# A change to a kernel

A Trainium2 kernel in raw Bass. Each change is traced through the code before it is run; then its result is given, and at the end why.

## The inputs

From the reference program:

~~~python
D_MODEL = 1024
BATCH = 1
SEQ = 512
DEPTH = 1
DEC_BATCH = 8
DEC_SEQ = 16
PAST_LEN = 128
CHUNK = 64
Q_BLOCK = 128
N_MIXERS = 2
SB_HEADS = 16
SB_HEAD_DIM = D_MODEL // SB_HEADS
RW_HEAD_DIM = 64
RW_HEADS = D_MODEL // RW_HEAD_DIM
DECAY_LORA = 64
AAA_LORA = 64
GATE_LORA = 160
N_EXPERTS = 16
N_GROUPS = 4
EXPERTS_PER_GROUP = N_EXPERTS // N_GROUPS
TOP_K = 2
D_EXPERT = 512
NORM_EPS = 1e-6
LNX_EPS = 64e-5
kernel_name = 'hybrid_stickbreak_rwkv7_grouped_moe_stream_step'
_drawn_inputs = setup_inputs
def setup_inputs(seed: int = 0) -> dict:
    key = jax.random.key(seed)
    ks = iter(jax.random.split(key, 48))
    f32 = jnp.float32
    nrm = lambda shape, scale: jax.random.normal(next(ks), shape, f32) * scale
    D = D_MODEL
    return {
        'x_prompt': nrm((BATCH, SEQ, D), 1.0),
        'x_sample': nrm((DEC_BATCH, DEC_SEQ, D), 1.0),
        'cache_sb_k': nrm((DEC_BATCH, PAST_LEN, SB_HEADS, SB_HEAD_DIM), 1.0),
        'cache_sb_v': nrm((DEC_BATCH, PAST_LEN, SB_HEADS, SB_HEAD_DIM), 1.0),
        'state_rw_wkv': nrm((DEC_BATCH, RW_HEADS, RW_HEAD_DIM, RW_HEAD_DIM), 0.5),
        'state_rw_shift': nrm((DEC_BATCH, 1, D), 1.0),
        'c_prompt': nrm((BATCH, D), 1.0),
        'c_sample': nrm((DEC_BATCH, D), 1.0),
        'ada_w': nrm((DEPTH, D, 6 * D), 0.5 * D ** -0.5),
        'ada_b': nrm((DEPTH, 6 * D), 0.02),
        'norm_mix_g': 1.0 + nrm((DEPTH, D), 0.02),
        'norm_ffn_g': 1.0 + nrm((DEPTH, D), 0.02),
        'final_norm_g': 1.0 + nrm((D,), 0.02),
        'sb_w_qkv': nrm((D, 3 * D), D ** -0.5),
        'sb_w_o': nrm((D, D), D ** -0.5),
        'rw_mu': jax.random.uniform(next(ks), (6, D), f32, 0.0, 1.0),
        'rw_w_r': nrm((D, D), D ** -0.5),
        'rw_w_k': nrm((D, D), D ** -0.5),
        'rw_w_v': nrm((D, D), D ** -0.5),
        'rw_w0': jax.random.uniform(next(ks), (D,), f32, -5.0, 0.0),
        'rw_w1': nrm((D, DECAY_LORA), D ** -0.5),
        'rw_w2': nrm((DECAY_LORA, D), 0.5 * DECAY_LORA ** -0.5),
        'rw_a0': nrm((D,), 0.3),
        'rw_a1': nrm((D, AAA_LORA), D ** -0.5),
        'rw_a2': nrm((AAA_LORA, D), 0.5 * AAA_LORA ** -0.5),
        'rw_g1': nrm((D, GATE_LORA), D ** -0.5),
        'rw_g2': nrm((GATE_LORA, D), GATE_LORA ** -0.5),
        'rw_k_k': 0.85 + nrm((D,), 0.02),
        'rw_k_a': 1.0 + nrm((D,), 0.02),
        'rw_r_k': nrm((RW_HEADS, RW_HEAD_DIM), 0.1),
        'rw_lnx_g': 1.0 + nrm((D,), 0.02),
        'rw_lnx_b': nrm((D,), 0.02),
        'rw_w_o': nrm((D, D), D ** -0.5),
        'router_w': nrm((D, N_EXPERTS), D ** -0.5),
        'router_bias': nrm((N_EXPERTS,), 0.01),
        'exp_w_gate': nrm((DEPTH, N_EXPERTS, D, D_EXPERT), D ** -0.5),
        'exp_w_up': nrm((DEPTH, N_EXPERTS, D, D_EXPERT), D ** -0.5),
        'exp_w_down': nrm((DEPTH, N_EXPERTS, D_EXPERT, D), D_EXPERT ** -0.5),
    }
def setup_inputs(seed=0):
    import zlib
    import numpy as np
    out = dict(_drawn_inputs(seed))
    spreads = {}
    factors = {'norm_mix_g': 3.01, 'final_norm_g': 2.883}
    for name, (base, spread) in spreads.items():
        noise = np.random.default_rng([zlib.crc32(name.encode()), seed]).standard_normal(out[name].shape)
        drawn = base * np.exp(spread * noise) if base else spread * noise
        out[name] = __import__('jax').numpy.asarray(drawn.astype(out[name].dtype))
    for name, factor in factors.items():
        out[name] = (out[name] * factor).astype(out[name].dtype)
    return out
~~~

## The kernel

This version passes the check below. Parts that the changes do not touch are left out, as marked.

~~~python
from contextlib import ExitStack
import concourse.bass as bass
from concourse import mybir
F32 = mybir.dt.float32
I32 = mybir.dt.int32
BF16 = mybir.dt.bfloat16
F32R = mybir.dt.float32r
ALU = mybir.AluOpType
ACT = mybir.ActivationFunctionType
AX_X = mybir.AxisListType.X
P = 128
D = 1024
KD = D // P
SEQ = 512
NS = 8
SS = 16
NSAM = NS * SS
PAST = 128
TOK = SEQ + NSAM
NT = TOK // P
NTP = SEQ // P
NC = 1 + NS
H = 16
HD = 64
NPAIR = H // 2
CW = 32
NG4 = P // CW
ADW = 512
BIAS_ROW = CW - 1
NE = 16
NGRP = 4
EPG = NE // NGRP
# ... lines 33 to 38 stand in the diff
        build(nc, io, ctx)
def build(nc, io, ctx):
    def sb(name, shape, dt=F32, c=ctx):
        return c.enter_context(nc.sbuf_tensor(name, shape, dt))
    def next_place():
        return -(-nc.sbuf_base // 32) * 32
    def sem(name):
        return ctx.enter_context(nc.semaphore(name))
    x_tok = sb("x_tok", [P, NT, D])
    h_T_at = next_place()
    h_T = sb("h_T", [P, KD, TOK])
    ident = sb("ident", [P, P])
# ... lines 51 to 62 left out
    phase_a = ExitStack()
    o_T_at = next_place()
    o_T = sb("o_T", [P, NPAIR, TOK], c=phase_a)
# ... lines 66 to 68 left out
    ada_w = sb("ada_w", [P, 3, KD, ADW], c=phase_a)
# ... lines 70 to 74 left out
    o_hi = nc.alloc_sbuf_tensor_at("o_hi", [P, NPAIR, TOK], F32R, offset=w_pair_at, align_bytes=32)
    wo_lo = nc.alloc_sbuf_tensor_at("wo_lo", [P, NPAIR, D], F32R, offset=ada_w_at + 4 * KD * ADW, align_bytes=32)
    wo_hi = nc.alloc_sbuf_tensor_at("wo_hi", [P, NPAIR, D // 2], F32R, offset=ada_w_at, align_bytes=32)
# ... lines 78 to 80 left out
    past_v = sb("past_v", [P, NS, P], c=phase_a)
    past_kT_at = next_place()
    past_kT = sb("past_kT", [P, NS, P], c=phase_a)
    q_T = sb("q_T", [P, TOK], c=phase_a)
    k_T = sb("k_T", [P, TOK], c=phase_a)
# ... lines 86 to 122 stand in the diff
    MAX_SLOTS = NE + 2 * TOK // P - 1
    exp_w = sb("exp_w", [P, 2, 3 * 4096])
    gate2 = sb("gate2", [P, 2, D])
# ... lines 126 to 154 left out
    base = sb("base", [P, NE])
# ... lines 156 to 185 left out
    UK = KD // RING
# ... lines 187 to 218 left out
    def zero_rows(n):
        return zeros[:, :].unsqueeze(1).to_broadcast([P, 2 * n, D // 2])
    z = ctx.enter_context(nc.psum_tensor("z", [P, ZC], F32))
    fill_ps = ctx.enter_context(nc.psum_tensor("fill_ps", [P, 2, 512], F32))
# ... lines 223 to 233 stand in the diff
    cv_v = io["cache_sb_v"].rearrange("s k h d -> k s (h d)")
    wo_v = io["sb_w_o"].rearrange("(k p) n -> p k n", p=P)
    xp_v = io["x_prompt"].rearrange("b (t p) d -> p (b t) d", p=P)
# ... lines 237 to 243 left out
    c_loaded = sem("c_loaded")
    x_loaded = sem("x_loaded")
    ada_loaded = [sem(f"ada_loaded{i}") for i in range(4)]
# ... lines 247 to 253 stand in the diff
    small_dve = sem("small_dve")
    small_act = sem("small_act")
    silu_sig = sem("silu_sig")
# ... lines 257 to 270 left out
    mod_T_mm = sem("mod_T_mm")
    ada_mm = sem("ada_mm")
    ada_kept = sem("ada_kept")
# ... lines 274 to 295 stand in the diff
    exp_loaded = [sem(f"{c}_loaded") for c in ("gate", "up", "down")]
    x_slot_loaded = sem("x_slot_loaded")
# ... lines 298 to 310 left out
    o_hi_ready = sem("o_hi_ready")
    o_lo_ready = sem("o_lo_ready")
    wo_hi_ready = sem("wo_hi_ready")
# ... lines 314 to 407 left out
        first = next_of(0)
# ... lines 409 to 422 left out
        before = next_of(m, -1)
        sp.wait_ge(lo_ready, units_before(m) + 2 * RING + KS)
        sp.nop(nofuse=True)
        sp.wait_ge(exp_loaded[2], 16 * (m + 1))
        sp.nop(nofuse=True)
        load_down(sp, *before, range(0, KS), exp_loaded[2])
        sp.wait_ge(down_ready, m)
        sp.nop(nofuse=True)
        load_down(sp, *before, range(KS, KF), last_down_loaded)
        sp.wait_ge(x_slot_loaded, 16 * m)
        sp.nop(nofuse=True)
# ... lines 434 to 445 left out
        more = {} if cond is None else {"cond": cond}
        dst = exp_w[:, bass.ds(b, 1), i * 4096:(i + 1) * 4096].rearrange("p b (k f) -> p b k f", f=(FE, FE, D)[i])
        src = io[("exp_w_gate", "exp_w_up", "exp_w_down")[i]][0].rearrange("e (p k) f -> p e k f", p=P)
        sp.dma_start(dst, src[:, bass.ds(e, 1)], **more).then_inc(exp_loaded[i], 16)
    def load_down(sp, e, cond, ks, done):
        dst = exp_w[:, bass.ds(e % 2, 1), 8192 + ks[0] * D:8192 + ks[0] * D + len(ks) * D].rearrange("p b (k f) -> p b k f", f=D)
        src = io["exp_w_down"][0].rearrange("e (p k) f -> p e k f", p=P)
# ... lines 453 to 466 left out
    def phase_b_pool(pool):
# ... lines 468 to 476 left out
        pool.affine_select(out=before_b[:, :], in_=before_b[:, :], compare_op=ALU.is_gt, fill=0.0, base=0,
                           pattern=[[1, P]], channel_multiplier=-1).then_inc(consts_b, 1)
# ... lines 479 to 501 left out
        for i, first in enumerate((-2.0 * P, -1.0 * P, -2.0 * P - 1.0)):
# ... lines 503 to 527 left out
        pool.nop(nofuse=True)
        pool.wait_ge(y_slot_stored, 16 * (m + 1))
        pool.nop(nofuse=True)
# ... lines 531 to 537 left out
        pool.nop(nofuse=True)
        pool.wait_ge(y_slot_stored, 16 * (m + 2))
        pool.nop(nofuse=True)
        gather_early(TILES[2:])
        for t in TILES:
            pool.indirect_dma_start(out=late_y[:, t, :], out_offset=None, in_=slots_out[:, :],
                                    in_offset=bass.IndirectOffsetOnAxis(ap=fetch_i[:, t, 1:2], axis=0)
                                    ).then_inc(gathered[t], 16)
    def rms(act, src, dst, done, count):
        act.activation(sq_tmp[:, :], src, ACT.Square, accum_out=dst).then_inc(sq_ready, 1)
# ... lines 548 to 553 stand in the diff
        for k in range(NPAIR):
            if k < NPAIR - 1:
# ... lines 556 to 558 left out
            act.activation(wo_hi[:, k, :], w_o[:, k, D // 2:D], ACT.Copy).then_inc(wo_hi_ready, 1)
        last = NT - 1
# ... lines 561 to 707 left out
    def rest_of_wo(dve, c, k):
        cols = slice(c * D // 2, (c + 1) * D // 2)
        dve.wait_ge(wo_hi_ready, c * NPAIR + k + 1)
        dve.tensor_tensor(wo_lo[:, k, cols], w_o[:, k, cols], wo_hi[:, k, :].bitcast(F32),
                          ALU.subtract).then_inc(wo_lo_ready, 1)
# ... lines 713 to 725 left out
        cols = slice(c * D // 2, (c + 1) * D // 2)
# ... lines 727 to 974 left out
    def project_out(pe, q, ks=range(NPAIR)):
        def acc(lhsT, rhs, start=False, stop=False):
            return pe.matmul(proj_ps(q), lhsT, rhs, start=start, stop=stop, skip_group_check=True)
        c, t = divmod(q, NT)
        if 2 <= q < 4:
            pe.wait_ge(rows_kept_act, 2)
        elif 4 <= q < 6:
            pe.wait_ge(rows_kept, 4)
        elif q >= 6:
            pe.wait_ge(proj_kept, q - 3)
        toks = slice(t * P, (t + 1) * P)
        for k in ks:
            if t == 0:
                pe.wait_ge(wo_lo_ready, c * NPAIR + k + 1)
                if c == 0:
                    pe.wait_ge(o_lo_ready, k + 1)
            acc(o_hi[:, k, toks], wo_hi[:, k, :], start=(k == 0))
            acc(o_hi[:, k, toks], wo_lo[:, k, 512 * c:512 * c + 512])
            mm = acc(o_lo[:, k, toks], wo_hi[:, k, :], stop=(k == NPAIR - 1))
            if q == NT - 1 and k < NPAIR - 1:
                mm.then_inc(wo_used, 1)
        if NPAIR - 1 in ks:
            mm.then_inc(proj_ready, 1)
# ... lines 998 to 1004 left out
    def phase_b_pe(pe):
        def acc(out, lhsT, rhs, start=False, stop=False):
            return pe.matmul(out, lhsT, rhs, start=start, stop=stop, skip_group_check=True)
        def spread(r):
            kind, part = r // 2, r % 2
            for c in range(2):
# ... lines 1011 to 1015 left out
                else:
                    mm = acc(out, sel_tok_r[:, part, :].bitcast(F32), mod_rows[:, j, :], start=True, stop=True)
            mm.then_inc(rows_mm, 1)
        pe.wait_ge(ada_kept, 4 + NPAIR)
        pe.wait_ge(bias_loaded, 16)
# ... lines 1021 to 1027 stand in the diff
        spread(3)
        project_out(pe, 0, range(NPAIR - 2, NPAIR))
        project_out(pe, 1, range(NPAIR - 2, NPAIR))
# ... lines 1031 to 1034 left out
        def turn_h2(u, ks=range(KD)):
# ... lines 1036 to 1219 left out
    FILLS = 9
# ... lines 1221 to 1225 left out
    def _(sp):
# ... lines 1227 to 1243 left out
        def store_pair(p):
            sp.wait_ge(fill_kept, (p + 1) * FILLS)
            c = bass.ds(p * P, P)
            sp.dma_start(kp_v[:, :, c], k_tok[:, 0:NTP, :]).then_inc(kv_stored, 16)
            sp.dma_start(vp_v[:, :, c], v_tok[:, 0:NTP, :]).then_inc(kv_stored, 16)
            sp.dma_start(ks_v[:, c], k_tok[:, NTP, :]).then_inc(kv_stored, 16)
            sp.dma_start(vs_v[:, c], v_tok[:, NTP, :]).then_inc(kv_stored, 16)
        load_pair(0, True)
        sp.dma_start(past_v[:, :, :], cv_v[:, :, 0:P]).then_inc(past_v_loaded, 16)
        sp.wait_ge(ada_mm, 1)
# ... lines 1254 to 1276 stand in the diff
    def _(pool):
# ... lines 1278 to 1293 stand in the diff
                               base=-CW * g, pattern=[[-1, NC]], channel_multiplier=1).then_inc(consts_set, 1)
            pool.affine_select(out=sel_tok[:, 0, :], in_=sel_tok[:, 0, :], compare_op=ALU.not_equal, fill=1.0,
                               base=-CW * g, pattern=[[0, P]], channel_multiplier=1).then_inc(consts_set, 1)
            pool.affine_select(out=sel_tok[:, 1, :], in_=sel_tok[:, 1, :], compare_op=ALU.not_equal, fill=1.0,
                               base=-CW * g - 1, pattern=[[-1, NS], [0, SS]],
                               channel_multiplier=1).then_inc(consts_set, 1)
# ... lines 1300 to 1326 stand in the diff
        act.wait_ge(c_loaded, 80)
        act.activation(c_tmp[0:NC, :], c_rows[0:NC, :], ACT.Sigmoid).then_inc(silu_sig, 1)
# ... lines 1329 to 1341 left out
        act.wait_ge(ada_mm, 3)
        split_w(0, [0])
        for k in range(KD):
            act.wait_ge(hT_ready, k + 1)
            act.activation(h_hi[:, k, 0:SEQ], h_T[:, k, 0:SEQ], ACT.Copy).then_inc(h_hi_ready, 1)
        split_w(0, [1, 2])
# ... lines 1348 to 1383 stand in the diff
            act.wait_ge(o_ready, p + 1)
            act.activation(o_T[:, bass.ds(p, 1), 0:SEQ], zb(0).unsqueeze(1), ACT.Copy)
            act.activation(o_T[:, bass.ds(p, 1), SEQ:TOK], zb(1, 0, P).unsqueeze(1), ACT.Copy).then_inc(o_kept, 1)
            if split:
                split_w(p + 2)
            if last:
                for k in (NPAIR - 2, NPAIR - 1):
                    act.wait_ge(o_kept, k + 2)
                    act.activation(o_hi[:, k, :], o_T[:, k, :], ACT.Copy).then_inc(o_hi_ready, 1)
# ... lines 1393 to 1398 left out
    def _(dve):
        dve.wait_ge(silu_sig, 1)
        dve.tensor_tensor(c_rows[0:NC, :], c_rows[0:NC, :], c_tmp[0:NC, :], ALU.mult).then_inc(silu_ready, 1)
        dve.wait_ge(setup_T, 1)
        dve.wait_ge(consts_set, 8)
        dve.tensor_copy(c_T[:, :, 0:NC], fill_ps[:, 0, 0:KD * NC].rearrange("p (k c) -> p k c", c=NC)).then_inc(setup_T_used, 1)
# ... lines 1405 to 1412 stand in the diff
            dve.wait_ge(ada_mm, j + 1)
            dve.tensor_copy(mod_rows[:, j, :], fill_ps[:, 1, :]).then_inc(ada_kept, 1)
        dve.wait_ge(mod_T_mm, 1)
        dve.tensor_tensor(mod_T[:, :, :], fill_ps[:, 0, 0:2 * KD * NC].rearrange("p (k c) -> p k c", c=NC),
                          ada_bT[:, 0:2 * KD].unsqueeze(2).to_broadcast([P, 2 * KD, NC]), ALU.add).then_inc(small_dve, 1)
# ... lines 1418 to 1438 left out
        def keep(p, f):
            dve.wait_ge(fill_ready, p * FILLS + fill_place(f) + 1)
            src = zb(4) if f == 8 else fill_ps[:, f % 2, :]
            blocks = src.rearrange("p (s k) -> p s k", k=P)
            if f == 0:
                ins = dve.tensor_scalar(q_T[:, 0:SEQ], src, SCALE, None, ALU.mult)
            elif f == 1:
                ins = dve.tensor_copy(k_T[:, 0:SEQ], src)
            elif f == 2:
                ins = dve.tensor_copy(v_T[:, :], src)
            elif f == 3:
                ins = dve.tensor_copy(qkv_s[:, :, :], blocks[:, 0:3])
            elif f < 6:
                ins = dve.tensor_copy(past_kT[:, 4 * (f - 4):4 * (f - 4) + 4, :], blocks)
            elif f == 6:
                dve.tensor_copy(k_tok[:, NTP, :], qkv_s[:, 1, :])
                ins = dve.tensor_copy(k_tok[:, 0:NTP, :], blocks)
            elif f == 7:
                dve.tensor_copy(v_tok[:, NTP, :], qkv_s[:, 2, :])
# ... lines 1458 to 1463 stand in the diff
        for a in range(2):
            ks = slice(4 * a, 4 * a + 4)
            hs = h_T[:, ks, SEQ:TOK]
            dve.wait_ge(xsT_ready, KD + 1 + a)
            for k in range(4 * a, 4 * a + 4):
                hv = h_T[:, k, SEQ:TOK].rearrange("p (s q) -> p s q", q=SS)
                src = zb(2 + a, 128 * (k % 4), 128 * (k % 4) + 128).rearrange("p (s q) -> p s q", q=SS)
# ... lines 1471 to 1478 left out
        dve.tensor_tensor(h_lo[:, :, SEQ:TOK], h_T[:, :, SEQ:TOK], h_hi[:, :, SEQ:TOK].bitcast(F32),
                          ALU.subtract).then_inc(h_lo_ready, 1)
        def keep_slice(p, src):
            dve.wait_ge(ada_mm, p + 5)
            dve.tensor_copy(mod_rows[:, bass.ds(p, 1), :], src.unsqueeze(1)).then_inc(ada_kept, 1)
# ... lines 1484 to 1552 stand in the diff
                split_w(p + 2)
        for f in (1, 2, 3, 4, 5, *LATE_FILLS):
            keep(0, f)
        dve.tensor_copy(zero_f[:, :], eps1[:, :]).then_inc(o_kept, 1)
        split_w(1)
        dve.wait_ge(consts_set, 11 + 3 * NG4)
# ... lines 1559 to 1565 stand in the diff
    def _(pe):
        def ada_slice(src, out):
            for k in range(KD):
                g = k % NG4
                mm = pe.matmul(out[CW * g:CW * g + CW, :], c_T[:, k, :], src[:, k, :],
                               start=(k < NG4), stop=(k >= NG4), skip_group_check=True)
            return mm
# ... lines 1573 to 1604 left out
        def project(p, f, first=False):
            out = fill_ps[:, f % 2, :]
            if f == 0 and not first:
                pe.wait_ge(fill_kept, p * FILLS - 1)
            elif f == 1 and not first:
                pe.wait_ge(fill_kept, p * FILLS)
# ... lines 1611 to 1617 stand in the diff
            if f < 3:
                pe.wait_ge(wp_lo_ready, 3 * p + f + 1)
                for k in range(KD):
                    if first and f == 0:
# ... lines 1622 to 1637 left out
            elif f < 8:
                src = (k_T, v_T)[f - 6]
# ... lines 1640 to 1642 left out
            mm.then_inc(fill_ready, 1)
        def acc(out, lhsT, rhs, start=False, stop=False):
# ... lines 1645 to 1738 stand in the diff
            transposes([xs[NTP][:, k * P:(k + 1) * P] for k in range(4 * a, 4 * a + 4)],
                       zb(2 + a)).then_inc(xsT_ready, 1)
        for f in (1, 2, 3, 4, 5, *LATE_FILLS):
# ... lines 1742 to 1748 stand in the diff
        "norm_mix_g", "norm_ffn_g", "final_norm_g", "sb_w_qkv", "sb_w_o", "router_w", "router_bias",
        "exp_w_gate", "exp_w_up", "exp_w_down"]
_OUTS = {"y_prompt": (1, SEQ, D), "y_sample": (NS, SS, D), "k_prompt": (1, SEQ, H, HD), "v_prompt": (1, SEQ, H, HD),
         "k_sample": (NS, SS, H, HD), "v_sample": (NS, SS, H, HD)}
def kernel(**inputs):
# ... lines 1754 to 1758 left out
    for name in _INS:
        a = _np.ascontiguousarray(inputs[name])
        arrays[f"in_{name}"] = a
        io[name] = nc.dram_tensor(f"in_{name}", a.shape, mybir.dt.from_np(a.dtype), kind="ExternalInput").ap()
    for name, shape in _OUTS.items():
        io[name] = nc.dram_tensor(f"out_{name}", shape, F32, kind="ExternalOutput").ap()
# ... lines 1765 to 1768 left out
~~~

## The check

Each version is built for the chip and then run in the instruction-level simulator with its race detector on. The run must end, and the outputs must be finite and agree with the reference within bounds. A version can fail by a data race, a semaphore race, a deadlock, NaN or inf, wrong values, a read of memory that it has not written, or a refusal by the build. The simulator fills memory that was never written with NaN and refuses most reads of bytes that still belong to an earlier tile.

## Change 1, to the kernel above

~~~diff
--- before.py
+++ after.py
@@ -33,6 +33,7 @@
 FE = 512
 KF = FE // P
 EPS = 1e-6
+HIDDEN = -1e30
 SCALE = HD ** -0.5
 def stream_step(nc, io):
     with ExitStack() as ctx:
@@ -86,37 +87,27 @@
     v_T_at = next_place()
     v_T = sb("v_T", [P, SEQ], c=phase_a)
     qkv_s = sb("qkv_s", [P, 3, P], c=phase_a)
-    sb("sums_end", [P, P], c=phase_a)
     k_tok = sb("k_tok", [P, NT, P], c=phase_a)
     v_tok = sb("v_tok", [P, NT, P], c=phase_a)
-    ntri_at = next_place()
-    ntri = sb("ntri", [P, P], c=phase_a)
-    ntri_r = nc.alloc_sbuf_tensor_at("ntri_r", [P, P], F32R, offset=ntri_at, align_bytes=32)
-    nones_at = next_place()
-    nones = sb("nones", [P, P], c=phase_a)
-    nones_r = nc.alloc_sbuf_tensor_at("nones_r", [P, P], F32R, offset=nones_at, align_bytes=32)
+    hidden = sb("hidden", [P, 4, P], BF16, c=phase_a)
+    ident_b = sb("ident_b", [P, P], BF16, c=phase_a)
+    q_eo = sb("q_eo", [P, 2, P], c=phase_a)
     zeros = sb("zeros", [P, D // 2], c=phase_a)
     c_T = sb("c_T", [P, KD, CW], c=phase_a)
     ZC = 6 * 512
     ZH = ZC // 2
-    SELF = 2048 + 256
-    PAST_AT = SELF + P
     ew_at = next_place()
     ew_t = sb("ew_t", [P, ZC], c=phase_a)
-    ew_sp = sb("ew_sp", [P, ZC], c=phase_a)
+    ew_a = sb("ew_a", [P, ZC], c=phase_a)
     ew_w = sb("ew_w", [P, ZC], c=phase_a)
-    sp_hi = nc.alloc_sbuf_tensor_at("sp_hi", [P, ZC], F32R, offset=ew_at, align_bytes=32)
-    sp_lo = nc.alloc_sbuf_tensor_at("sp_lo", [P, ZC], F32R, offset=ew_at + 8 * ZC, align_bytes=32)
     rows_lo = nc.alloc_sbuf_tensor_at("rows_lo", [P, 6, ADW], F32R, offset=mod_rows_at, align_bytes=32)
     rows_hi = nc.alloc_sbuf_tensor_at("rows_hi", [P, 6, ADW], F32R, offset=ew_at, align_bytes=32)
-    sp_sums = nc.alloc_sbuf_tensor_at("sp_sums", [P, 2, 4 * P], F32, offset=v_T_at, align_bytes=32)
-    sums_lo = nc.alloc_sbuf_tensor_at("sums_lo", [P, 2, 4 * P], F32R, offset=v_T_at, align_bytes=32)
-    sums_hi = nc.alloc_sbuf_tensor_at("sums_hi", [P, 2, 4 * P], F32R, offset=past_kT_at, align_bytes=32)
+    ada_w11 = nc.alloc_sbuf_tensor_at("ada_w11", [P, KD, ADW], F32, offset=h_T_at, align_bytes=32)
     ada_w3 = nc.alloc_sbuf_tensor_at("ada_w3", [P, KD, ADW], F32, offset=ew_at + 4 * (ZC + 2 * D), align_bytes=32)
     c_rows = mod_rows[:, 6:8, :].rearrange("p a n -> p (a n)")
     c_tmp = mod_rows[:, 4:6, :].rearrange("p a n -> p (a n)")
     in_rows = v_T[0:64, 0:P]
-    xs = [ew_t[:, 0:1024], ew_t[:, 1024:2048], ew_t[:, 2048:3072], ew_sp[:, 0:1024], ew_sp[:, 1024:2048]]
+    xs = [ew_t[:, 0:1024], ew_t[:, 1024:2048], ew_t[:, 2048:3072], ew_a[:, 0:1024], ew_a[:, 1024:2048]]
     x_sq = o_T[:, :, :].rearrange("p k n -> p (k n)")[:, 0:D]
     w_o = ada_w[:, 1:3, :, :].rearrange("p a k n -> p (a k n)").rearrange("p (k n) -> p k n", n=D)
     phase_a.close()
@@ -223,11 +214,15 @@
     turned_pick = z[:, 2048:2048 + NT * P]
     def zb(b, a=0, e=512):
         return z[:, 512 * b + a:512 * b + e]
-    def blocks_of(buf, first, step, n):
-        lo = first - first % step
-        return buf[:, lo:lo + step * n].rearrange("p (n c) -> p n c", c=step)[:, :, first % step:first % step + P]
-    def two_of(buf, first, step):
-        return bass.AP(tensor=buf, offset=first, ap=[[ZC, P], [step, 2], [1, P]])
+    def backwards(buf, first, n):
+        return bass.AP(tensor=buf, offset=first + n - 1, ap=[[ZC, P], [-1, n]])
+    Q_ROWS = (896, 0, 512, 1024)
+    PAST_ROWS = 256
+    SEGMENTS = ((1024, 512), (512, 384), (896, P), (0, 256), (256, 256))
+    K_ROWS = (0, 512, 1024, 896)
+    SELF_T, PAST_T = 1280, 1408
+    TURNS = tuple((K_ROWS[kb] + P * (qt - kb), Q_ROWS[qt] + P * kb) for kb in range(NTP) for qt in range(kb, NTP)) \
+        + ((SELF_T, PAST_ROWS + P), (PAST_T, PAST_ROWS))
     ada_v = io["ada_w"].rearrange("o (k p) n -> p (o k) n", p=P)
     qkv_v = io["sb_w_qkv"].rearrange("(k p) n -> p k n", p=P)
     ck_v = io["cache_sb_k"].rearrange("s k h d -> k s (h d)")
@@ -247,7 +242,7 @@
     wqkv_loaded = [sem(f"w{c}_loaded") for c in "qkv"]
     past_k_loaded = sem("past_k_loaded")
     past_v_loaded = sem("past_v_loaded")
-    wo_loaded = sem("wo_loaded")
+    wo_loaded = [sem(f"wo{c}_loaded") for c in range(2)]
     kv_stored = sem("kv_stored")
     y_stored = sem("y_stored")
     consts_set = sem("consts_set")
@@ -274,22 +269,16 @@
     z_ready = sem("z_ready")
     fill_ready = sem("fill_ready")
     fill_kept = sem("fill_kept")
-    abs_ready = sem("abs_ready")
-    exp_ready = sem("exp_ready")
-    ln_ready = sem("ln_ready")
-    sp_ready = sem("sp_ready")
-    sp_masked = sem("sp_masked")
-    keep_sum = sem("keep_sum")
-    sp_hi_ready = sem("sp_hi_ready")
-    sp_lo_ready = sem("sp_lo_ready")
-    sums_ready = sem("sums_ready")
-    sums_hi_ready = sem("sums_hi_ready")
-    sums_lo_ready = sem("sums_lo_ready")
-    tri_ready = sem("tri_ready")
+    ada11_loaded = sem("ada11_loaded")
+    hidden_set = sem("hidden_set")
+    left_ready = sem("left_ready")
+    take_ready = sem("take_ready")
+    scanned = sem("scanned")
+    ident_b_ready = sem("ident_b_ready")
     sel_ready = sem("sel_ready")
-    logw_ready = sem("logw_ready")
     w_ready = sem("w_ready")
-    w_masked = sem("w_masked")
+    wT_mm = sem("wT_mm")
+    wT_kept = sem("wT_kept")
     o_ready = sem("o_ready")
     o_kept = sem("o_kept")
     rows_loaded = sem("rows_loaded")
@@ -548,6 +537,7 @@
         act.wait_ge(sq_ready, count)
         act.activation(dst, dst, ACT.Sqrt, scale=1.0 / D, bias=eps1[:, 0:1]).then_inc(done, 1)
     def phase_b_act(act):
+        act.wait_ge(wo_loaded[1], 16)
         for r, dst in ((1, gate1), (3, shift2)):
             act.wait_ge(rows_mm, r + 1)
             act.activation(dst[:, 1, :], pair_ps(r), ACT.Copy).then_inc(rows_kept_act, 1)
@@ -1021,7 +1011,8 @@
         pe.wait_ge(sel_ready, 1)
         spread(0)
         spread(1)
-        project_out(pe, 1, range(3, NPAIR - 2))
+        project_out(pe, 0, range(4, NPAIR - 2))
+        project_out(pe, 1, range(NPAIR - 2))
         pe.wait_ge(o_kept, 1 + NPAIR)
         spread(2)
         pe.wait_ge(rows_kept, 1)
@@ -1254,23 +1245,25 @@
         sp.dma_start(ada_w[:, 0], ada_v[:, :, 4 * ADW:5 * ADW]).then_inc(ada_loaded[0], 16)
         sp.dma_start(slots_out_z[:, 0:2, :], zero_rows(1)).then_inc(y_slot_stored, 16)
         load_pair(1, False)
-        def serve_pair(p, more, w_o_too=False):
+        def serve_pair(p, more, last_loads=False):
             sp.dma_start(slots_in_z[:, bass.ds(p * 2 * ZIN, 2 * ZIN), :], zero_rows(ZIN)).then_inc(zeros_stored, 16)
             sp.dma_start(slots_out_z[:, bass.ds(p * 2 * ZOUT + 2, 2 * ZOUT), :], zero_rows(ZOUT)).then_inc(zeros_stored, 16)
             store_pair(p)
             if more:
                 load_pair(p + 2, False)
+            if last_loads:
+                sp.wait_ge(fill_ready, (NPAIR - 1) * FILLS + 4)
+                sp.dma_start(w_o[:, :, 0:D // 2], wo_v[:, :, 0:D // 2]).then_inc(wo_loaded[0], 16)
+                sp.dma_start(ada_w11[:, :, :], ada_v[:, :, 11 * ADW:12 * ADW]).then_inc(ada11_loaded, 16)
+                sp.dma_start(w_o[:, :, D // 2:D], wo_v[:, :, D // 2:D]).then_inc(wo_loaded[1], 16)
             sp.wait_ge(o_ready, p + 1)
             sp.dma_start(past_v[:, :, :], cv_v[:, :, bass.ds((p + 1) * P, P)]).then_inc(past_v_loaded, 16)
-            if w_o_too:
-                sp.wait_ge(fill_ready, NPAIR * FILLS)
-                sp.dma_start(w_o[:, 0:NPAIR // 2], wo_v[:, 0:NPAIR // 2]).then_inc(wo_loaded, 16)
-            sp.wait_ge(ada_mm, p + 5)
-            sp.dma_start(ada_w[:, 0], ada_v[:, :, bass.ds((p + 5) * ADW, ADW)]).then_inc(ada_loaded[0], 16)
+            if not last_loads:
+                sp.wait_ge(ada_mm, p + 5)
+                sp.dma_start(ada_w[:, 0], ada_v[:, :, bass.ds((p + 5) * ADW, ADW)]).then_inc(ada_loaded[0], 16)
         with sp.Fori(0, NPAIR - 2) as p:
             serve_pair(p, True)
-        serve_pair(NPAIR - 2, False, w_o_too=True)
-        sp.dma_start(w_o[:, NPAIR // 2:NPAIR], wo_v[:, NPAIR // 2:NPAIR]).then_inc(wo_loaded, 16)
+        serve_pair(NPAIR - 2, False, last_loads=True)
         store_pair(NPAIR - 1)
         phase_b_sync(sp)
     @block.gpsimd
@@ -1278,16 +1271,16 @@
         pool.memset(ident[:, :], 0.0).then_inc(consts_set, 1)
         pool.memset(sum_sel[:, :], 0.0).then_inc(consts_set, 1)
         pool.memset(sel_tok[:, :, :], 0.0).then_inc(consts_set, 1)
-        pool.memset(ntri[:, :], -1.0).then_inc(consts_set, 1)
-        pool.memset(nones[:, :], -1.0).then_inc(consts_set, 1)
+        pool.memset(hidden[:, :, :], 0.0).then_inc(consts_set, 1)
+        pool.memset(q_eo[:, :, :], 0.0).then_inc(consts_set, 1)
         pool.memset(eps1[:, :], EPS).then_inc(consts_set, 1)
         pool.memset(zeros[:, :], 0.0).then_inc(consts_set, 1)
         pool.memset(c_T[:, :, :], 0.0).then_inc(consts_set, 1)
         pool.wait_ge(consts_set, 8)
         pool.affine_select(out=ident[:, :], in_=ident[:, :], compare_op=ALU.not_equal, fill=1.0, base=0,
                            pattern=[[-1, P]], channel_multiplier=1).then_inc(consts_set, 1)
-        pool.affine_select(out=ntri[:, :], in_=ntri[:, :], compare_op=ALU.is_ge, fill=0.0, base=0,
-                           pattern=[[-1, P]], channel_multiplier=1).then_inc(consts_set, 1)
+        pool.affine_select(out=hidden[:, 0:2, :], in_=hidden[:, 0:2, :], compare_op=ALU.is_gt, fill=HIDDEN, base=0,
+                           pattern=[[0, 2], [-1, P]], channel_multiplier=1).then_inc(consts_set, 1)
         for g in range(NG4):
             pool.wait_ge(consts_set, 10 + 3 * g)
             pool.affine_select(out=sum_sel[:, :], in_=sum_sel[:, :], compare_op=ALU.not_equal, fill=1.0,
@@ -1300,27 +1293,14 @@
         pool.wait_ge(consts_set, 10 + 3 * NG4)
         pool.affine_select(out=sel_tok[:, :, :], in_=sel_tok[:, :, :], compare_op=ALU.not_equal, fill=1.0,
                            base=-BIAS_ROW, pattern=[[0, 2], [0, P]], channel_multiplier=1).then_inc(consts_set, 1)
-        def causal(buf, half):
-            for first, step, n in (((0, 512, 3), (1408, 512, 1)), ((1536, 384, 2), (2048, 256, 4)))[half]:
-                v = buf[:, first:first + P] if n == 1 else blocks_of(buf, first, step, n)
-                last = pool.affine_select(out=v, in_=v, compare_op=ALU.is_gt, fill=0.0, base=0,
-                                          pattern=[[0, n], [1, P]] if n > 1 else [[1, P]], channel_multiplier=-1)
-            return last
-        def mask(buf, ready, done, p):
-            pool.wait_ge(ready, 2 * p + 1)
-            pool.nop(nofuse=True)
-            causal(buf, 0).then_inc(done, 1)
-            pool.wait_ge(ready, 2 * p + 2)
-            pool.nop(nofuse=True)
-            causal(buf, 1).then_inc(done, 1)
-            pool.wait_ge(done, 3 * p + 2)
-            pool.nop(nofuse=True)
-            v = blocks_of(buf, SELF, 512, 2).rearrange("p a (s q) -> p a s q", s=NS)
-            pool.affine_select(out=v, in_=v, compare_op=ALU.is_ge, fill=0.0, base=0,
-                               pattern=[[0, 2], [-SS, NS], [0, SS]], channel_multiplier=1).then_inc(done, 1)
-        with pool.Fori(0, NPAIR) as p:
-            mask(ew_sp, sp_ready, sp_masked, p)
-            mask(ew_w, w_ready, w_masked, p)
+        pool.affine_select(out=hidden[:, 3, :], in_=hidden[:, 3, :], compare_op=ALU.is_gt, fill=HIDDEN, base=0,
+                           pattern=[[-1, P]], channel_multiplier=1).then_inc(hidden_set, 1)
+        pool.wait_ge(hidden_set, 1)
+        own = hidden[:, 3, :].rearrange("p (s j) -> p s j", s=NS)
+        pool.affine_select(out=own, in_=own, compare_op=ALU.is_ge, fill=HIDDEN, base=SS - 1,
+                           pattern=[[SS, NS], [0, SS]], channel_multiplier=-1).then_inc(hidden_set, 1)
+        for k in range(NPAIR):
+            rest_of_wo(pool, 0, k)
         phase_b_pool(pool)
     @block.scalar
     def _(act):
@@ -1348,36 +1328,35 @@
         act.wait_ge(hT_ready, KD + 2 * KD)
         act.activation(h_hi[:, :, SEQ:TOK], h_T[:, :, SEQ:TOK], ACT.Copy).then_inc(h_hi_ready, 1)
         split_w(1)
+        act.preload_act_table(ACT.Sigmoid)
         def attend(p, split, last=False):
-            halves = (slice(0, ZH), slice(ZH, ZC))
+            heads = (slice(0, ZH), slice(ZH, ZC))
+            def round_o(ks):
+                for k in ks:
+                    act.activation(o_hi[:, k, :], o_T[:, k, :], ACT.Copy).then_inc(o_hi_ready, 1)
+            def round_wo(ks):
+                for k in ks:
+                    act.activation(wo_hi[:, k, :], w_o[:, k, 0:D // 2], ACT.Copy).then_inc(wo_hi_ready, 1)
             if last:
                 act.wait_ge(fill_ready, NPAIR * FILLS)
                 act.wait_ge(o_kept, NPAIR - 1)
-                for k in range(NPAIR - 2):
-                    act.activation(o_hi[:, k, :], o_T[:, k, :], ACT.Copy).then_inc(o_hi_ready, 1)
-            for i, a in enumerate(halves):
-                act.wait_ge(abs_ready, 2 * p + i + 1)
-                act.activation(ew_t[:, a], ew_t[:, a], ACT.Exp, scale=-1.0).then_inc(exp_ready, 1)
-            for i, a in enumerate(halves):
-                act.wait_ge(exp_ready, 2 * p + i + 1)
-                act.activation(ew_t[:, a], ew_t[:, a], ACT.Ln, bias=1.0).then_inc(ln_ready, 1)
-            for i, a in enumerate(halves):
-                act.wait_ge(sp_masked, 3 * p + (1, 3)[i])
-                act.activation(sp_hi[:, a], ew_sp[:, a], ACT.Copy).then_inc(sp_hi_ready, 1)
-            act.activation(sums_hi[:, :, 0:P], blocks_of(ew_sp, 2048, 512, 2), ACT.Copy).then_inc(sums_hi_ready, 1)
-            act.wait_ge(sums_ready, 3 * p + 3)
-            act.activation(sums_hi[:, :, P:4 * P], sp_sums[:, :, P:4 * P], ACT.Copy).then_inc(sums_hi_ready, 1)
+                round_o(range(2))
+                act.wait_ge(wo_loaded[0], 16)
+                act.wait_ge(ada_mm, 3 + NPAIR)
+                round_wo(range(2))
+            act.wait_ge(z_ready, p + 1)
+            for a in heads:
+                act.activation(ew_a[:, a], z[:, a], ACT.Sigmoid, scale=-1.0).then_inc(left_ready, 1)
+            for a in heads:
+                act.activation(ew_t[:, a], z[:, a], ACT.Sigmoid).then_inc(take_ready, 1)
             if last:
-                act.wait_ge(wo_loaded, 32)
-                act.wait_ge(ada_mm, 4 + NPAIR)
-                for k in range(NPAIR - 2):
-                    act.activation(wo_hi[:, k, :], w_o[:, k, 0:D // 2], ACT.Copy).then_inc(wo_hi_ready, 1)
-            act.wait_ge(logw_ready, p + 1)
-            for a in halves:
-                act.activation(ew_w[:, a], z[:, a], ACT.Exp).then_inc(w_ready, 1)
+                round_o(range(2, NPAIR - 2))
+                round_wo(range(2, NPAIR - 2))
+            for h, a in enumerate(heads):
+                act.wait_ge(wT_mm, 2 * p + h + 1)
+                act.activation(ew_w[:, a], z[:, a], ACT.Copy).then_inc(wT_kept, 1)
             if last:
-                for k in (NPAIR - 2, NPAIR - 1):
-                    act.activation(wo_hi[:, k, :], w_o[:, k, 0:D // 2], ACT.Copy).then_inc(wo_hi_ready, 1)
+                round_wo((NPAIR - 2, NPAIR - 1))
                 act.wait_ge(bias_loaded, 16)
                 for j in range(6):
                     act.activation(rows_hi[:, j, :], mod_rows[:, j, :], ACT.Copy).then_inc(rows_hi_ready, 1)
@@ -1405,8 +1384,7 @@
         dve.tensor_copy(ada_bT[:, :], fill_ps[:, 0, 128:128 + 6 * KD]).then_inc(setup_T_used, 1)
         dve.tensor_copy(norm_gT[:, :], fill_ps[:, 0, 128 + 6 * KD:128 + 8 * KD]).then_inc(setup_T_used, 1)
         dve.wait_ge(consts_set, 10)
-        dve.tensor_copy(ntri_r[:, :], ntri[:, :]).then_inc(tri_ready, 1)
-        dve.tensor_copy(nones_r[:, :], nones[:, :]).then_inc(tri_ready, 1)
+        dve.tensor_copy(ident_b[:, :], ident[:, :]).then_inc(ident_b_ready, 1)
         dve.wait_ge(std_ready, 1)
         dve.reciprocal(rstd[:, :], rstd[:, :]).then_inc(rstd_ready, 1)
         for j in range(4):
@@ -1458,6 +1436,10 @@
                 ins = dve.tensor_copy(v_tok[:, 0:NTP, :], blocks)
             elif f == 8:
                 dve.tensor_scalar(q_T[:, SEQ:TOK], src[:, 0:P], SCALE, None, ALU.mult)
+                for e in range(2):
+                    cols = src[:, 0:P].rearrange("p (g e i) -> p g e i", e=2, i=SS)[:, :, e, :]
+                    dst = q_eo[:, e, :].rearrange("p (g e i) -> p g e i", e=2, i=SS)[:, :, e, :]
+                    dve.tensor_scalar(dst, cols, SCALE, None, ALU.mult)
                 ins = dve.tensor_copy(k_T[:, SEQ:TOK], src[:, P:2 * P])
             ins.then_inc(fill_kept, 1)
         keep(0, 0)
@@ -1484,69 +1466,46 @@
         def rest_of_o(k):
             dve.wait_ge(o_hi_ready, k + 1)
             dve.tensor_tensor(o_lo[:, k, :], o_T[:, k, :], o_hi[:, k, :].bitcast(F32), ALU.subtract).then_inc(o_lo_ready, 1)
-        last_q = sp_sums[:, :, P:2 * P]
-        two_q = sp_sums[:, :, 2 * P:4 * P]
-        def attend(p, more, split, slice_too=True):
-            halves = (slice(0, ZH), slice(ZH, ZC))
+        def attend(p, more, split):
+            def scan(h):
+                dve.wait_ge(left_ready, 2 * p + h + 1)
+                for first, n in SEGMENTS:
+                    first += h * ZH
+                    ins = dve.tensor_tensor_scan(backwards(ew_a, first, n), backwards(ew_a, first, n), zeros[:, 0:n], 1.0,
+                                                 ALU.mult, ALU.add)
+                ins.then_inc(scanned, 1)
+            def weigh(h):
+                a, b = h * ZH, h * ZH + ZH - 1
+                dve.wait_ge(take_ready, 2 * p + h + 1)
+                dve.wait_ge(scanned, 2 * p + h + 1)
+                dve.tensor_tensor(ew_t[:, a:b], ew_t[:, a:b], ew_a[:, a + 1:b + 1], ALU.mult).then_inc(w_ready, 1)
             if not more:
-                for k in range(3):
+                for k in range(2):
                     rest_of_o(k)
-            for i, a in enumerate(halves):
-                dve.wait_ge(z_ready, 2 * p + i + 1)
-                dve.tensor_scalar(ew_t[:, a].bitcast(I32), z[:, a].bitcast(I32), 0x7FFFFFFF, None,
-                                  ALU.bitwise_and).then_inc(abs_ready, 1)
+            scan(0)
+            scan(1)
             if more:
                 keep(p + 1, 0)
-            else:
-                keep_slice(p - 1, fill_ps[:, 1, :])
-                for k in range(3, NPAIR - 2):
-                    rest_of_o(k)
-            for i, a in enumerate(halves):
-                dve.wait_ge(ln_ready, 2 * p + i + 1)
-                dve.scalar_tensor_tensor(out=ew_sp[:, a], in0=z[:, a], scalar=0.0, in1=ew_t[:, a],
-                                         op0=ALU.max, op1=ALU.add).then_inc(sp_ready, 1)
+            weigh(0)
             if more:
                 keep(p + 1, 1)
-            dve.wait_ge(sp_hi_ready, 2 * p + 1)
-            dve.tensor_tensor(sp_lo[:, halves[0]], ew_sp[:, halves[0]], sp_hi[:, halves[0]].bitcast(F32),
-                              ALU.subtract).then_inc(sp_lo_ready, 1)
-            dve.wait_ge(sp_masked, 3 * p + 3)
-            dve.tensor_tensor(last_q, blocks_of(ew_sp, 2048 + P, 512, 2), blocks_of(ew_sp, 1408, 512, 2),
-                              ALU.add).then_inc(sums_ready, 1)
-            dve.tensor_tensor(two_q[:, :, 0:P], blocks_of(ew_sp, 1024 + P, 512, 2), blocks_of(ew_sp, 2048, 512, 2),
-                              ALU.add).then_inc(sums_ready, 1)
-            dve.wait_ge(sums_ready, 3 * p + 1)
-            dve.tensor_tensor(two_q[:, :, P:2 * P], blocks_of(ew_sp, 1024 + 2 * P, 512, 2), last_q,
-                              ALU.add).then_inc(sums_ready, 1)
-            dve.wait_ge(sp_hi_ready, 2 * p + 2)
-            dve.tensor_tensor(sp_lo[:, halves[1]], ew_sp[:, halves[1]], sp_hi[:, halves[1]].bitcast(F32),
-                              ALU.subtract).then_inc(sp_lo_ready, 1)
-            dve.wait_ge(sums_hi_ready, 2 * p + 1)
-            dve.tensor_tensor(sums_lo[:, :, 0:P], blocks_of(ew_sp, 2048, 512, 2), sums_hi[:, :, 0:P].bitcast(F32),
-                              ALU.subtract).then_inc(sums_lo_ready, 1)
-            dve.wait_ge(sums_hi_ready, 2 * p + 2)
-            dve.tensor_tensor(sums_lo[:, :, P:4 * P], sp_sums[:, :, P:4 * P], sums_hi[:, :, P:4 * P].bitcast(F32),
-                              ALU.subtract).then_inc(sums_lo_ready, 1)
+            weigh(1)
             if more:
-                dve.wait_ge(logw_ready, p + 1)
                 for f in (2, 3, 4, 5, 8):
                     keep(p + 1, f)
-            if not more:
+                dve.wait_ge(kv_stored, 64 * (p + 1))
+                dve.wait_ge(o_ready, p + 1)
+                for f in (6, 7):
+                    keep(p + 1, f)
+                keep_slice(p, zb(3))
+            else:
                 keep_slice(p, fill_ps[:, 1, :])
-                for k in range(NPAIR):
-                    rest_of_wo(dve, 0, k)
+                for k in range(2, NPAIR - 2):
+                    rest_of_o(k)
                 for j in range(6):
                     dve.wait_ge(rows_hi_ready, j + 1)
                     dve.tensor_tensor(rows_lo[:, j, :], mod_rows[:, j, :], rows_hi[:, j, :].bitcast(F32),
                                       ALU.subtract).then_inc(rows_lo_ready, 1)
-            if more:
-                dve.wait_ge(kv_stored, 64 * (p + 1))
-                dve.wait_ge(o_ready, p + 1)
-                for f in (6, 7):
-                    keep(p + 1, f)
-                if slice_too:
-                    keep_slice(p, zb(5))
-            else:
                 for k in (NPAIR - 2, NPAIR - 1):
                     rest_of_o(k)
             if split:
@@ -1559,7 +1518,7 @@
         dve.tensor_copy(sel_tok_r[:, :, :], sel_tok[:, :, :]).then_inc(sel_ready, 1)
         with dve.Fori(0, NPAIR - 2) as p:
             attend(p, True, True)
-        attend(NPAIR - 2, True, False, slice_too=False)
+        attend(NPAIR - 2, True, False)
         attend(NPAIR - 1, False, False)
         phase_b_dve(dve)
     @block.tensor
@@ -1611,7 +1570,7 @@
             elif f == 8:
                 out = zb(4)
                 if not first:
-                    pe.wait_ge(w_ready, 2 * p)
+                    pe.wait_ge(wT_kept, 2 * p)
                 pe.wait_ge(fill_kept, p * FILLS + 4)
             elif f >= 2:
                 pe.wait_ge(fill_kept, p * FILLS + f - 1)
@@ -1645,94 +1604,86 @@
             return pe.matmul(out, lhsT, rhs, start=start, stop=stop, skip_group_check=True)
         def acc(out, lhsT, rhs, start=False, stop=False):
             return pe.matmul(out, lhsT, rhs, start=start, stop=stop, skip_group_check=True)
-        def scores(p, slices):
+        def scores(p):
             pe.wait_ge(fill_kept, p * FILLS + 7)
             pe.wait_ge(o_kept, p + 1)
-            def score(h, bank, a, k, queries, start):
+            def score(h, at, queries, keys, start=False):
                 d = slice(HD * h, HD * h + HD)
-                n = queries.stop - queries.start
-                return acc(zb(bank + h, a, a + n), k[d], q_T[d, queries], start=start)
+                at += h * ZH
+                return acc(z[:, at:at + keys.stop - keys.start], q_T[d, queries], k_T[d, keys], start=start)
             for h in range(2):
-                score(h, 0, 0, k_T[:, 0:P], slice(0, SEQ), True)
+                score(h, Q_ROWS[3], slice(3 * P, SEQ), slice(0, SEQ), True)
             for h in range(2):
-                score(h, 2, 0, k_T[:, P:2 * P], slice(P, SEQ), True)
+                score(h, Q_ROWS[2], slice(2 * P, 3 * P), slice(0, 3 * P), True)
             for h in range(2):
-                mm = score(h, 2, 384, k_T[:, 3 * P:4 * P], slice(3 * P, SEQ), False)
+                score(h, Q_ROWS[0], slice(0, P), slice(0, P))
+            pe.wait_ge(ada_kept, p + 4)
+            for h in range(2):
+                score(h, Q_ROWS[1], slice(P, 2 * P), slice(0, 2 * P), True)
+            for h in range(2):
+                score(h, PAST_ROWS + P, slice(SEQ, TOK), slice(SEQ, TOK))
+            for e in range(2):
+                for g in range(NG4):
+                    for h in range(2):
+                        d, at, own = slice(HD * h, HD * h + HD), h * ZH + PAST_ROWS, slice(CW * g, CW * g + CW)
+                        acc(z[own, at:at + P], q_eo[d, e, own], past_kT[d, 2 * g + e, :])
+            pe.wait_ge(ident_b_ready, 1)
+            pe.wait_ge(hidden_set, 2)
+            for h in range(2):
+                for at, lo, hi in ((Q_ROWS[3] + 3 * P, 0, 1), (Q_ROWS[2] + 2 * P, 0, 2), (Q_ROWS[1] + P, 1, 4)):
+                    at += h * ZH
+                    mm = acc(z[:, at:at + P * (hi - lo)], ident_b[:, :],
+                             hidden[:, lo:hi, :].rearrange("p a n -> p (a n)"), stop=True)
             mm.then_inc(z_ready, 1)
-            pe.wait_ge(ada_kept, slices)
-            for h in range(2):
-                score(h, 4, 0, k_T[:, 2 * P:3 * P], slice(2 * P, SEQ), True)
-            for h in range(2):
-                score(h, 4, 256, k_T[:, SEQ:TOK], slice(SEQ, TOK), False)
-            for s in range(NS):
-                for h in range(2):
-                    mm = score(h, 4, 384 + SS * s, past_kT[:, s, :], slice(SEQ + SS * s, SEQ + SS * (s + 1)), False)
-            mm.then_inc(z_ready, 1)
-        def keep_sums(p):
-            pe.wait_ge(tri_ready, 2)
-            for b in range(6):
-                if b % 3 == 0:
-                    pe.wait_ge(sp_lo_ready, 2 * p + 1 + b // 3)
-                acc(zb(b), ntri_r[:, :], sp_hi[:, 512 * b:512 * b + 512])
-                acc(zb(b), ntri_r[:, :], sp_lo[:, 512 * b:512 * b + 512])
-            for sp in (sp_hi, sp_lo):
-                for h in range(2):
-                    acc(two_of(z, 2048 + 512 * h + P, PAST_AT - 2048 - P), nones_r[:, :],
-                        two_of(sp, 1408 + 512 * h, SELF - 1408))
-            for h in range(2):
-                acc(zb(h, P, 2 * P), nones_r[:, :].bitcast(F32), ew_sp[:, 1024 + 512 * h:1024 + 512 * h + P])
-            pe.wait_ge(sums_lo_ready, 2 * p + 2)
-            for h in range(2):
-                for sums in (sums_hi, sums_lo):
-                    acc(zb(h, 2 * P, 4 * P), nones_r[:, :], sums[:, h, 2 * P:4 * P])
-                    mm = acc(zb(2 + h, P, 3 * P), nones_r[:, :], sums[:, h, 0:2 * P], stop=(h == 1))
-            mm.then_inc(logw_ready, 1)
+        def turn_w(p, h):
+            pe.wait_ge(w_ready, 2 * p + h + 1)
+            for dst, src in TURNS:
+                mm = pe.transpose(z[:, h * ZH + dst:h * ZH + dst + P], ew_t[:, h * ZH + src:h * ZH + src + P], ident[:, :])
+            mm.then_inc(wT_mm, 1)
         def values(p):
-            pe.wait_ge(w_masked, 3 * p + 3)
+            pe.wait_ge(wT_kept, 2 * p + 2)
             pe.wait_ge(fill_kept, (p + 1) * FILLS)
             pe.wait_ge(past_v_loaded, 16 * (p + 1))
             for kb in range(NTP):
                 for h in range(2):
-                    src = (512 * h, 1024 + 512 * h, 2048 + 512 * h, 1408 + 512 * h)[kb]
+                    src = h * ZH + K_ROWS[kb]
                     n = SEQ - kb * P
                     acc(z[HD * h:HD * h + HD, kb * P:SEQ], v_tok[:, kb, HD * h:HD * h + HD],
                         ew_w[:, src:src + n], start=(kb == 0))
             for h in range(2):
                 acc(z[HD * h:HD * h + HD, 512:640], v_tok[:, NTP, HD * h:HD * h + HD],
-                    ew_w[:, SELF + 512 * h:SELF + 512 * h + P], start=True)
+                    ew_w[:, h * ZH + SELF_T:h * ZH + SELF_T + P], start=True)
             for s in range(NS):
                 for h in range(2):
-                    c = PAST_AT + 512 * h + SS * s
+                    c = h * ZH + PAST_T + SS * s
                     mm = acc(z[HD * h:HD * h + HD, 512 + SS * s:512 + SS * (s + 1)],
                              past_v[:, s, HD * h:HD * h + HD], ew_w[:, c:c + SS])
             mm.then_inc(o_ready, 1)
-        def modulate(p, out):
+        def modulate(p):
             pe.wait_ge(ada_loaded[0], 16 * (p + 2))
-            ada_slice(ada_w[:, 0], out).then_inc(ada_mm, 1)
-        def attend(p, more, slice_too=True):
-            scores(p, p + 4 if more else p + 3)
+            ada_slice(ada_w[:, 0], zb(3)).then_inc(ada_mm, 1)
+        def attend(p, more):
+            scores(p)
             if more:
                 for f in range(3):
                     project(p + 1, f)
-            else:
-                pe.wait_ge(fill_kept, NPAIR * FILLS)
-                modulate(p - 1, fill_ps[:, 1, :])
-                pe.wait_ge(ada_kept, p + 4)
-                modulate(p, fill_ps[:, 1, :])
-            keep_sums(p)
-            if more:
+                turn_w(p, 0)
+                turn_w(p, 1)
                 for f in (3, 4, 5, 8):
                     project(p + 1, f)
-            else:
-                project_out(pe, 0, range(NPAIR - 2))
-                pe.wait_ge(ada_kept, 4 + NPAIR)
-                project_out(pe, 1, range(3))
-            values(p)
-            if more:
+                values(p)
                 for f in (6, 7):
                     project(p + 1, f)
-            if more and slice_too:
-                modulate(p, zb(5))
+                modulate(p)
+                return
+            pe.wait_ge(fill_kept, NPAIR * FILLS)
+            project_out(pe, 0, range(2))
+            pe.wait_ge(ada11_loaded, 16)
+            ada_slice(ada_w11, fill_ps[:, 1, :]).then_inc(ada_mm, 1)
+            turn_w(p, 0)
+            turn_w(p, 1)
+            project_out(pe, 0, range(2, 4))
+            values(p)
         project(0, 0, first=True)
         for a in range(2):
             pe.wait_ge(hT_ready, 3 + a)
@@ -1742,7 +1693,7 @@
             project(0, f, first=True)
         with pe.Fori(0, NPAIR - 2) as p:
             attend(p, True)
-        attend(NPAIR - 2, True, slice_too=False)
+        attend(NPAIR - 2, True)
         attend(NPAIR - 1, False)
         phase_b_pe(pe)
 _INS = ["x_prompt", "x_sample", "cache_sb_k", "cache_sb_v", "c_prompt", "c_sample", "ada_w", "ada_b",
~~~

### Trace

1. The diff in order.
 - `HIDDEN = -1e30`.
 - SBUF: `sums_end`, `ntri`, `nones` go; `hidden` (bf16), `ident_b` (bf16), `q_eo` arrive. `ew_sp` becomes `ew_a`; the `sp_*`/`sums_*` aliases go; `ada_w11` lies at `h_T_at`.
 - z layout: `Q_ROWS`, `PAST_ROWS`, `SEGMENTS`, `K_ROWS`, `TURNS`, `backwards`.
 - Semaphores: `wo_loaded` becomes two; the softplus set gives way to `left_ready`, `take_ready`, `scanned`, `wT_mm`, `wT_kept`, `hidden_set`, `ident_b_ready`, `ada11_loaded`.
 - Phase B: a wait on `wo_loaded[1]`; `project_out` ranges move.
 - SP: `last_loads`. Pool: masks are built once, and `rest_of_wo(pool, 0, k)`.
 - ScalarE: sigmoids, then copies of transposed weights. VectorE: backward scans, `weigh`, `q_eo`.
 - PE: scores by query rows, `turn_w`, `values`, and `modulate` into bank 3.

2. Space: 3 × 512 = 1536 bytes go; 1024 + 256 + 1024 = 2304 come. Growth is 768 bytes per partition; the full total cannot be formed from the printed lines.

3. Does every z column get written, with correct bits? ZH = 1536, so head 0 holds banks 0-2 and head 1 banks 3-5. Bank 2 is qt3, 512 columns, `start=True`. Bank 1 is qt2 (512-895, `start=True`), then qt0 (896-1023, no start). Bank 0 is qt1 (0-255, `start=True`), self 384-511, past 256-383. The Trainium skill's PSUM page says a first matmul clears bits for the whole bank over the written quadrants, and later ones overwrite where clear; qt1 writes 128 rows, so self and past find clear bits. Past for g = 0: e=0 overwrites rows 0-31 with sample 0 and zeros; e=1 adds sample 1. g = 3 ends with samples 6 and 7. All 1536 columns are covered. The two heads use row tiles 0-63 and 64-127 but never one bank, so different row tiles do not meet there.

4. Are the masks right? `hidden[0:2]` keeps row > column; slot 2 stays 0; slot 3 is strict, then `16s + 15 - row >= 0` hides earlier samples' keys. Applied: qt3 diagonal 1408-1535 gets slot 0; 768-1023 gets slots 0,1 (the qt2 and qt0 diagonals); 128-511 gets slots 1,2,3 (qt1 diagonal, past, self). Each matches. The identity product contributes exact zeros elsewhere, since HIDDEN is finite.

5. Who writes the new constants before use? The memsets of `hidden` and `q_eo` are among the eight `consts_set` increments; Pool waits 8 before the selects, and 10 before continuing, which covers `hidden[0:2]`. PE waits `hidden_set` 2. VectorE waits 8 before any `keep`, so `q_eo` writes follow its memset. `ident_b` comes after `consts_set` 10 and is waited on. The total remains 8+2+12+1 = 23 = 11+3·4.

6. Scan. The segments 1024-1535, 512-895, 896-1023, 0-255 and 256-511 tile the head. `backwards` begins at first+n-1 with step -1; for (1024,512) in head 1 it starts at 3071, inside ZC = 3072. In-place input and output visit the same elements in the same order. `zeros[:, 0:n]` needs at most 512 columns, its full width, set by Pool before `consts_set` 8. `weigh` uses the product at column j+1. Does a segment's last key pick up the next segment? Columns 255, 511, 895, 1023 are last keys of strict masks, hidden in every row, so take is sigmoid(-1e30) = 0. Column 1535 is not multiplied but is 0 as well. Past 383 times scan at 384 is intended: self keys follow past, and hidden keys contribute a factor of 1.

7. Transposes: kb0 fills 0-511, kb1 512-895, kb3 896-1023, kb2 1024-1279, self 1280-1407, past 1408-1535. Ten plus two blocks make 1536. `values` reads n = 512, 384, 256, 128 at those offsets, which agrees.

8. Bank ordering. `turn_w(p,0)` waits `w_ready` 2p+1, which follows `take_ready` 2p+1, so head 0's banks are no longer read. ScalarE may still read banks 3-5, which differ. Copying head 0 overlaps transposes into head 1 only. Fill 8 writes bank 4 after `wT_kept` 2(p+1). `values` writes banks 0,1 after `wT_kept` 2p+2. `modulate` writes bank 3; `keep_slice(p, zb(3))` makes `ada_kept` p+5. Does the next `scores` touch bank 3 first? Its early matmuls use banks 2,5,1,4; qt1 waits `ada_kept, p + 4`, which for p+1 is p+5. Bank 4's fill 8 is the seventh keep, covered by `p * FILLS + 7`. Bank 1's old output is covered by `o_kept` p+1.

9. SBUF reuse across pairs. ScalarE's next sigmoids overwrite `ew_a` and `ew_t`; it has waited both `wT_mm`, which follow `weigh` and the reads by PE. `ew_w` is rewritten after `o_ready`. `q_T`, `k_T`, `q_eo` and `past_kT` are rewritten only after a `fill_ready` issued on PE behind `scores`; the skill's tensor page says matmuls complete in program order.

10. Waiting cycle in a middle pair? PE: scores, f0-f2, turns, f3,4,5,8, values, f6,7, modulate. VectorE: scans, keep 0, weigh 0, keep 1, weigh 1, the rest. f2 needs keep 0; turn 1 needs keep 1, whose fill precedes it on PE. f3 needs keep 1. Keeps 6,7 need `o_ready` and `kv_stored`, neither dependent on them. No cycle.

11. ada slices. `ada_w[0]` receives slice 0, slice 4, then 5-10 from serves 0-5: eight loads, and modulate(6) waits 128. Slice 11 goes to `ada_w11`. ada_mm reaches 4+7+1 = 12, which `keep_slice(7)` waits for. ScalarE's `ada_mm` 11 guards `wo_hi` over slot 0.

12. Early loads at `fill_ready` 67: the old wait was 72 for `w_o`. Count 67 means f0-f3 of pair 7 are done, the last fills with fresh weight-product work as the keeps show (f3 produces `qkv_s`; f4,5 past keys, f8 and f6,7 turns). The aliases at `h_T_at` and inside `ada_w` stand partly in left-out lines; the printed lines show no later reader.

13. Last pair. ScalarE rounds o 0,1 and, after `wo_loaded[0]`, w_o 0,1. Pool and VectorE supply the lo parts; PE runs k 0-1, slice 11, turns, k 2-3, values. ScalarE rounds 2-5 before waiting `wT_mm`, so k 2-3 can proceed. VectorE does `rest_of_o(2..5)` after `keep_slice`, needing `ada_mm` 12, which PE issues before its turns. `project_out` 0 covers 0-1, 2-3, 4-5, 6-7; `project_out` 1 covers 0-5, 6-7, after `ada_kept` 12 at the head of phase B. `rest_of_wo` on Pool touches SBUF only. Its increments and VectorE's later ones share `wo_lo_ready`, yet half 1 waits for `wo_hi_ready` above 8. The waits in lines 556-558 that guard this are left out. `rows_hi` covers `ew_t`, after both `wT_mm`.

14. Weighing: no fault was found. The riskiest new access is qt1's write of bank 3 by the next `scores`, against the read of bank 3's slice, closed by `pe.wait_ge(ada_kept, p + 4)` ahead of qt1. Residual doubt lies in the negative-step scan operand and the aliases in left-out lines. The forecast is a pass.

Verdict before the run: it passes the check (chance of passing: 77 in 100).

### Result

The version passed the check. It also gave the right result on a Trainium2 chip.

## Why change 1 passed

A near version failed with a semaphore race:

~~~text
SemaphoreRace: PE (I-3342) waits for semaphore $102 ada_loaded0 >= 128, which can be met by SP (I-173) (incremented it to 128) and also by SP (I-185) (incremented it to 144): on hardware the wait may pass after either.
~~~

From that version to this one (the hunks that bear on the fault; 3 others are left out):

~~~diff
--- before.py
+++ after.py
@@ -270,4 +270,5 @@
     fill_ready = sem("fill_ready")
     fill_kept = sem("fill_kept")
+    ada11_loaded = sem("ada11_loaded")
     hidden_set = sem("hidden_set")
     left_ready = sem("left_ready")
@@ -1253,7 +1254,7 @@
             if last_loads:
                 sp.wait_ge(fill_ready, (NPAIR - 1) * FILLS + 4)
-                sp.dma_start(w_o[:, :, 0:D // 2], wo_v[:, :, 0:D // 2]).then_inc(wo_loaded, 16)
-                sp.dma_start(ada_w11[:, :, :], ada_v[:, :, 11 * ADW:12 * ADW]).then_inc(ada_loaded[0], 16)
-                sp.dma_start(w_o[:, :, D // 2:D], wo_v[:, :, D // 2:D]).then_inc(wo_loaded, 16)
+                sp.dma_start(w_o[:, :, 0:D // 2], wo_v[:, :, 0:D // 2]).then_inc(wo_loaded[0], 16)
+                sp.dma_start(ada_w11[:, :, :], ada_v[:, :, 11 * ADW:12 * ADW]).then_inc(ada11_loaded, 16)
+                sp.dma_start(w_o[:, :, D // 2:D], wo_v[:, :, D // 2:D]).then_inc(wo_loaded[1], 16)
             sp.wait_ge(o_ready, p + 1)
             sp.dma_start(past_v[:, :, :], cv_v[:, :, bass.ds((p + 1) * P, P)]).then_inc(past_v_loaded, 16)
@@ -1659,7 +1660,7 @@
                              past_v[:, s, HD * h:HD * h + HD], ew_w[:, c:c + SS])
             mm.then_inc(o_ready, 1)
-        def modulate(p, src, out):
+        def modulate(p):
             pe.wait_ge(ada_loaded[0], 16 * (p + 2))
-            ada_slice(src, out).then_inc(ada_mm, 1)
+            ada_slice(ada_w[:, 0], zb(3)).then_inc(ada_mm, 1)
         def attend(p, more):
             scores(p)
@@ -1674,9 +1675,10 @@
                 for f in (6, 7):
                     project(p + 1, f)
-                modulate(p, ada_w[:, 0], zb(3))
+                modulate(p)
                 return
             pe.wait_ge(fill_kept, NPAIR * FILLS)
             project_out(pe, 0, range(2))
-            modulate(p, ada_w11, fill_ps[:, 1, :])
+            pe.wait_ge(ada11_loaded, 16)
+            ada_slice(ada_w11, fill_ps[:, 1, :]).then_inc(ada_mm, 1)
             turn_w(p, 0)
             turn_w(p, 1)
~~~

The change could most easily have broken at the last ada load. SP issues slice 11 after `sp.wait_ge(fill_ready, (NPAIR - 1) * FILLS + 4)`, which is 67. PE reaches 67 at f3 of pair 7, inside `attend(NPAIR - 2, True)`, ahead of `modulate(6)`, whose `pe.wait_ge(ada_loaded[0], 16 * (p + 2))` asks for 128. Nothing on SP waits for slice 10 to land before slice 11 is issued.

In the near version slice 11 also did `.then_inc(ada_loaded[0], 16)`. The message names that: PE's wait for 128 can be met by SP I-173 (to 128) or by SP I-185 (to 144).

Here `.then_inc(ada11_loaded, 16)` and `pe.wait_ge(ada11_loaded, 16)` leave 128 as the last value of `ada_loaded[0]`, so only slice 10 can complete it. The rule comes from the message and from the Trainium skill's DMA page: two DMAs in flight must not share a semaphore on which a wait asks for the earlier one's count alone, because the later one's early engine completions can fill the count. The near version on a chip: not run.

The two halves of `w_o` shared `wo_loaded` too, but the near version's waits on it are not printed. If one of them asked for 16, it likely carried the same fault, though the message does not name it; `wo_loaded[0]` and `wo_loaded[1]` separate them.

The trace in hindsight. Step 11 came nearest: "eight loads, and modulate(6) waits 128" is right (8 × 16 = 128), and it sends slice 11 to `ada_w11`. It never says that slice 11 can be in flight before that wait, nor that `ada11_loaded` is what keeps the count unambiguous; the two halves of `w_o` were not tested for it either. So the forecast came without the closest risk being argued.

Steps 11, 12 and 13 lean partly on left-out lines: the load of slice 0, the readers under `h_T` and `ada_w`, and the waits in `phase_b_act`. The pass settles for the simulator the doubts about the negative-step scan and the aliases, and the chip gave the right result.

To carry over. When a change issues a DMA earlier or adds one to a stream, check whether it can be in flight with another DMA on the same semaphore while a wait for the lower count is still to pass; if so, give it its own semaphore, or an order that puts it after that wait or after the other DMA's completion, or, where the waiter can wait for both, let the wait ask for the total, as `act.wait_ge(c_loaded, 80)` does.
